# A change to a kernel

A Trainium2 kernel in raw Bass. Each change is traced through the code before it is run; then its result is given, and at the end why.

## The inputs

From the reference program:

~~~python
D_MODEL = 1024
BATCH = 1
SEQ = 256
DEPTH = 2
DEC_BATCH = 1
DEC_SEQ = 64
PAST_LEN = 128
CHUNK = 64
H_A = 4
DK_A = 128
DV_A = 128
CONV_W = 4
H_B = 4
DH_B = 64
BAND_CHUNKS = 8
REL_CLIP = 128
H_C = 4
DK_C = 64
DV_C = 64
ROPE_BASE = 10000.0
D_FF = 2816
EPS = 1e-6
NEG_INF = -1e30
MIX_A = H_A * DV_A
MIX_B = H_B * DH_B
MIX_C = H_C * DV_C
MIX = MIX_A + MIX_B + MIX_C
CONV_DIM = 2 * H_A * DK_A + H_A * DV_A
BAND = BAND_CHUNKS * CHUNK
IN_SIZES = (CONV_DIM, MIX_A, H_A, H_A, MIX_B, MIX_B, MIX_B, H_C * DK_C, H_C * DK_C, MIX_C, MIX_C)
IN_COLS = sum(IN_SIZES)
kernel_name = "hybrid_streaming_encoder_step"
_drawn_inputs = setup_inputs
def setup_inputs(seed: int = 0) -> dict:
    key = jax.random.key(seed)
    ks = jax.random.split(key, 32)
    f32 = jnp.float32
    nrm = lambda k, shape, scale: jax.random.normal(k, shape, f32) * scale
    band_len = min(BAND, PAST_LEN)
    dt = jnp.exp(jax.random.uniform(ks[20], (DEPTH, H_A), f32, math.log(1e-3), math.log(1e-1)))
    return {
        "x_prompt": nrm(ks[0], (BATCH, SEQ, D_MODEL), 1.0),
        "x_sample": nrm(ks[1], (DEC_BATCH, DEC_SEQ, D_MODEL), 1.0),
        "state_gdn": nrm(ks[2], (DEPTH, DEC_BATCH, H_A, DK_A, DV_A), DK_A ** -0.5),
        "state_conv": nrm(ks[3], (DEPTH, DEC_BATCH, CONV_W - 1, CONV_DIM), 1.0),
        "cache_band_k": nrm(ks[4], (DEPTH, DEC_BATCH, band_len, H_B, DH_B), 1.0),
        "cache_band_v": nrm(ks[5], (DEPTH, DEC_BATCH, band_len, H_B, DH_B), 1.0),
        "state_ret": nrm(ks[6], (DEPTH, DEC_BATCH, H_C, DK_C, DV_C), 0.5),
        "norm_ffn1": 1.0 + nrm(ks[7], (DEPTH, D_MODEL), 0.02),
        "w_ffn1_gate": nrm(ks[8], (DEPTH, D_MODEL, D_FF), D_MODEL ** -0.5),
        "w_ffn1_up": nrm(ks[9], (DEPTH, D_MODEL, D_FF), D_MODEL ** -0.5),
        "w_ffn1_down": nrm(ks[10], (DEPTH, D_FF, D_MODEL), D_FF ** -0.5),
        "norm_mix": 1.0 + nrm(ks[11], (DEPTH, D_MODEL), 0.02),
        "w_in": nrm(ks[12], (DEPTH, D_MODEL, IN_COLS), D_MODEL ** -0.5),
        "conv_w": nrm(ks[13], (DEPTH, CONV_W, CONV_DIM), CONV_W ** -0.5),
        "a_log": jnp.log(jax.random.uniform(ks[14], (DEPTH, H_A), f32, 1.0, 16.0)),
        "dt_bias": dt + jnp.log(-jnp.expm1(-dt)),
        "gdn_norm": 1.0 + nrm(ks[15], (DEPTH, DV_A), 0.02),
        "rel_bias": nrm(ks[16], (DEPTH, H_B, 2 * REL_CLIP + 1), 0.1),
        "w_out": nrm(ks[17], (DEPTH, MIX, D_MODEL), MIX ** -0.5),
        "norm_ffn2": 1.0 + nrm(ks[18], (DEPTH, D_MODEL), 0.02),
        "w_ffn2_gate": nrm(ks[19], (DEPTH, D_MODEL, D_FF), D_MODEL ** -0.5),
        "w_ffn2_up": nrm(ks[21], (DEPTH, D_MODEL, D_FF), D_MODEL ** -0.5),
        "w_ffn2_down": nrm(ks[22], (DEPTH, D_FF, D_MODEL), D_FF ** -0.5),
        "norm_final": 1.0 + nrm(ks[23], (D_MODEL,), 0.02),
    }
def setup_inputs(seed=0):
    import zlib
    import numpy as np
    out = dict(_drawn_inputs(seed))
    spreads = {}
    factors = {'norm_ffn1': 3.756,
     'gdn_norm': 22.617,
     'rel_bias': 23.104,
     'norm_ffn2': 5.332,
     'norm_final': 8.48,
     'cache_band_k': 3.996,
     'cache_band_v': 3.036}
    for name, (base, spread) in spreads.items():
        noise = np.random.default_rng([zlib.crc32(name.encode()), seed]).standard_normal(out[name].shape)
        drawn = base * np.exp(spread * noise) if base else spread * noise
        out[name] = jnp.asarray(drawn.astype(out[name].dtype))
    for name, factor in factors.items():
        out[name] = (out[name] * factor).astype(out[name].dtype)
    return out
~~~

## The kernel

This version passes the check below. Parts that the changes do not touch are left out, as marked.

~~~python
from contextlib import ExitStack
import math
import numpy as np
import concourse.bass as bass
from concourse import mybir
F32 = mybir.dt.float32
F32R = mybir.dt.float32r
ACT = mybir.ActivationFunctionType
ALU = mybir.AluOpType
AX_X = mybir.AxisListType.X
P = 128
DEPTH, D_MODEL, D_FF = 2, 1024, 2816
SEQ, DEC = 256, 64
T = SEQ + DEC
PAST = 128
EPS = 1e-6
NEG = -1e30
KD = D_MODEL // P
KF = D_FF // P
NJ = KF // 2
H = 4
CONV_W, CONV_DIM = 4, 1536
CB = CONV_DIM // P
# ... lines 24 to 26 left out
PAD = CONV_W - 1
UPW = PAD + SEQ + PAD + DEC
CW = UPW - PAD
TILES = [(0, 0, 128), (128, 128, 128), (256, 256 + PAD, 64)]
LN_EXP = "natural_log_exp_and_others"
RAW, SPLIT = 3, 2
# ... lines 33 to 41 left out
BUFFERS = ("vb", "kt", "aT", "Vt", "U", "Us", "Vn", "Ysb", "lm")
# ... lines 43 to 52 left out
PARTS = 4
HB, QB = 64, 32
LEVELS = {t: [s for s in (2, 4, 8, 16, 32, 64) if s < L] for t, (_, _, L) in enumerate(TILES)}
def work(text):
    return [tuple(int(x) if x.isdigit() else x for x in word.split(":")) for word in text.split()]
PE_WORK = work("""
# ... lines 59 to 93 stand in the diff
sl:4 sl:5 sl:6 sl:7 store:r2 store:g1 store:btok store:lc store:r1 store:g2
""")
def ranks(*orders):
# ... lines 97 to 99 left out
        for step in order:
            seen[step[0]] = seen.get(step[0], 0) + 1
            out[step] = seen[step[0]]
    return out
RANK = ranks(PE_WORK, ACT_WORK, DVE_WORK, POOL_WORK)
# ... lines 105 to 111 stand in the diff
    for s in PE_WORK:
        if s == ("stat",):
            yield ("stat", 1)
        elif s[0] not in ("part", "proj", "tail"):
            yield s
    yield ("stat", 2)
# ... lines 118 to 126 left out
    if u == U_IN + TAIL:
        return KD * QB
    return DOWN_K * P if any(u0 + 2 * NJ <= u < u0 + U_FFN for u0 in (U_FFN1, U_FFN2)) else SLOT
# ... lines 130 to 137 stand in the diff
    i = np.arange(P)
    f = np.float32
    parts = {}
# ... lines 141 to 147 stand in the diff
    parts["block_ident"] = (j == q).astype(f)
    parts["level1"] = ((j // 2 == q // 2) & (j % 2 == 0) & (q % 2 == 1)).astype(f)
    for s in (2, 4, 8, 16):
        parts[f"below{s}"] = ((j // (2 * s) == q // (2 * s)) & (j // s % 2 == 1) & (q // s % 2 == 0)).astype(f)
    parts["mean64"] = (i[:, None] // 64 == i[None, :] // 64).astype(f) / f(64)
# ... lines 153 to 164 left out
    for L in (128, 64):
        parts[f"gk{L}"] = (np.exp(lg[None, :] * (L - 1.0 - i[:, None])) * 0.125).astype(f)
        parts[f"gl{L}"] = np.stack([np.exp(lg[2 * b + i // 64] * L) for b in range(2)], 1).astype(f)
    at, n = {}, 0
    for k, v in parts.items():
        at[k] = (n, v.shape[1])
        n += v.shape[1]
    return np.concatenate(list(parts.values()), 1), at
def build(nc, x_prompt, x_sample, state_gdn, state_conv, cache_k, cache_v, state_ret, norm_ffn1, w_g1, w_u1, w_d1,
          norm_mix, w_in, conv_w, a_log, dt_bias, gdn_norm, rel_bias, w_out, norm_ffn2, w_g2, w_u2, w_d2,
          norm_final, consts, y_prompt, y_sample, p_gdn, p_conv, p_k, p_v, p_ret, s_gdn, s_conv, s_k, s_v, s_ret):
    _, CAT = constants()
    ctx = ExitStack()
    with ctx:
        def sb(name, shape, dt=F32):
            return ctx.enter_context(nc.sbuf_tensor(name, shape, dt))
        def sem(name):
            return ctx.enter_context(nc.semaphore(name))
# ... lines 183 to 193 left out
        tmp = sb("tmp", [P, 8, CW])
        rstd = sb("rstd", [P, T])
        par_all = sb("par_all", [P, DEPTH, NPAR])
        bias = sb("bias", [P, H, 256])
        ck = sb("ck", [P, 256])
        cv = sb("cv", [P, 256])
# ... lines 200 to 206 left out
        with ExitStack() as ffn:
            act_hi = ffn.enter_context(nc.sbuf_tensor("act_hi", [P, KF, T], F32R))
            act_lo = ffn.enter_context(nc.sbuf_tensor("act_lo", [P, KF, T], F32R))
            gs = ffn.enter_context(nc.sbuf_tensor("gs", [P, 2, T], F32))
# ... lines 211 to 219 left out
        with ExitStack() as mixed:
            mixed.enter_context(nc.sbuf_tensor("q_rows", [P, 4 * CW + 8], F32))
            o_hi = mixed.enter_context(nc.sbuf_tensor("o_hi", [P, KD, T], F32R))
        qkv = sb("qkv", [P, CB, CW])
# ... lines 224 to 229 left out
        gc = sb("gc", [P, 2, T])
        lastc = sb("lastc", [P, 2, PAD, CB])
        lastr = sb("lastr", [2 * PAD * CB, P])
# ... lines 233 to 239 stand in the diff
        B = []
        for t in range(2):
# ... lines 242 to 250 left out
        B[2].update({n: sb(f"{n}2", [P, H, DEC])[:, :, :] for n in ("U", "lm", "aT", "Ysb")}, Us=B[0]["Us"],
                    Vt=square(B[2]["Vn"], H * DEC, DEC))
# ... lines 253 to 259 left out
        eD = [None, B[1]["Us"], square(early, H * P + H * DEC, DEC)]
# ... lines 261 to 266 left out
        def joined(Vn):
            return square(Vn, H * DEC, DEC)[0:HB]
# ... lines 269 to 274 stand in the diff
        pR = sb("pR", [P, 2, 64])
        oC = sb("oC", [P, 2, T])
        mx = sb("mx", [P, 3, 3, 2])
        pT0 = sb("pT", [P, 512])
        pT = [pT0, B[2]["kt"].rearrange("p h v -> p (h v)")]
        btk = sb("btk", [P, 3, 256])
        btv = sb("btv", [P, 3, 256])
        kcT = ck[:, :].rearrange("p (b t) -> p b t", b=2)
        ctk, ctv = ck, cv
# ... lines 284 to 286 left out
        psum = ctx.enter_context(nc.psum_tensor("psum", [P, 8, 512], F32))
        def C(name, rows=P, cols=None):
            at, n = CAT[name]
            return cst[0:rows, at:at + (cols or n)]
# ... lines 291 to 310 left out
            def S(name, n):
                return marks[name], layer * PER_LAYER[name] + n
# ... lines 313 to 325 left out
        def small(key):
            return psum[:, 4 + USE[key][0], :]
        def banks_of(layer):
# ... lines 329 to 335 left out
            def fill(ins, key):
                ins.then_inc(filled[USE[key][0]], 1)
            def wait_filled(eng, key):
                k, n = use(key)
                eng.wait_ge(filled[k], n + 1)
            def wait_drained(eng, key):
                k, n = use(key)
                eng.wait_ge(drained[k], n + 1)
            return open_bank, fill, wait_filled, wait_drained
        class Engine:
# ... lines 346 to 352 left out
            def do(self, ins, name=None):
                if name is None:
                    self.done += 1
                    ins.then_inc(self.step, 1)
                    self.eng.wait_ge(self.step, self.done)
                    return
                self.counts[name] = self.counts.get(name, 0) + 1
                ins.then_inc(marks[name], 1)
                self.eng.wait_ge(marks[name], self.counts[name])
            def drain(self, ins, key):
                k, n = USE[key]
                ins.then_inc(drained[k], 1)
                self.eng.wait_ge(drained[k], self.layer * BANK_USES[k] + n + 1)
# ... lines 366 to 385 left out
        def _(sp):
            def load(layer, u, src):
                sp.wait_ge(lo_done, layer * UNITS + u + 1)
                n = src.shape[1] * src.shape[2]
                dst = raw[:, u % RAW, 0:n].rearrange("p (k c) -> p k c", k=src.shape[1])
# ... lines 391 to 418 left out
        def _(pool):
# ... lines 420 to 426 left out
                return pool.tensor_tensor(spare[:, n:n + 1], C("eps"), C("eps"), ALU.add)
# ... lines 428 to 436 left out
            for layer in range(DEPTH):
                S = marks_of(layer)
                open_bank, fill, wait_filled, wait_drained = banks_of(layer)
# ... lines 440 to 462 left out
                me.do(pool.tensor_scalar(row[:, 0:P], C("ones", H), row[:, P:P + 1], None, ALU.mult))
# ... lines 464 to 481 left out
                for step in POOL_WORK:
# ... lines 483 to 497 left out
                    elif kind == "ug":
                        L = TILES[t][2]
                        ug = B[t]["Us"]
                        pool.wait_ge(*S("gates_done", 1))
                        me.do(pool.memset(B[t]["Vt"][0:L, :, 0:L], 0.0))
                        if t == 2:
                            wait_filled(pool, ("D", 0))
                            ug = square(ug, 0, DEC)
# ... lines 506 to 551 left out
        def _(pe):
            def products(layer, u, i, nk, nb, hi, lo, banks, k0=0, start=True, stop=True, before=None, slot=None):
# ... lines 554 to 558 left out
                for k in range(nk):
                    if before:
                        before(k)
                    for b in range(nb):
                        out = psum[:, banks[b], 0:T]
                        at = k * width + b * P
# ... lines 565 to 644 left out
            keys_ready = max(RANK["silu", 2], RANK["silu", 3])
# ... lines 646 to 665 left out
            for layer in range(DEPTH):
                S = marks_of(layer)
                open_bank, fill, wait_filled, wait_drained = banks_of(layer)
# ... lines 669 to 676 left out
                for step in PE_WORK:
                    kind, t = step[0], (step[1] if len(step) > 1 else None)
                    if kind == "part":
                        part, s = step[2], slot_of(U_IN + t)
                        nb, parts, ks = 2, PARTS, KD // PARTS
# ... lines 682 to 687 left out
                        for k in range(part * ks, part * ks + ks):
# ... lines 689 to 692 left out
                            for b in range(nb):
                                out = psum[:, 2 - 2 * (t % 2) + b, 0:T]
                                at = (k * nb + b) * P
# ... lines 696 to 710 left out
                    if kind == "proj":
                        at = step[2]
# ... lines 713 to 732 left out
                    if kind in PER_TILE:
                        c0, p0, L = TILES[t]
                        vb, kt, aT, Vt, U, Us, Vn, Ysb, lm = map(B[t].get, BUFFERS)
                        ug, vn = Us if t < 2 else square(Us, 0, DEC), vn_of[t]
# ... lines 737 to 741 left out
                    if kind in ("sA", "sB"):
                        b = t // 2
                    if kind == "ba":
                        pe.wait_ge(*S("unit_out", RANK["out", TAIL]))
                        for n, (c0, _, L) in enumerate(TILES):
# ... lines 747 to 755 stand in the diff
                            mm = pe.matmul(bank[0:L, H * n:H * n + H], C("utri", L, L), gt[0:L, G, n, :],
                                           start=True, stop=True)
                        fill(mm, step)
                    elif kind == "vt":
                        pe.wait_ge(*S("silu_done", max(RANK["silu", 4], RANK["silu", 5])))
                        for h in range(H):
                            mm = turn(bank[0:L, h * P:(h + 1) * P], qkv[:, 2 * H + h, p0:p0 + L])
                        fill(mm, step)
                    elif kind == "D":
                        pe.wait_ge(*S("spread", RANK["ug", t]))
                        fill(pe.matmul(bank[:, 0:H * L].rearrange("p (h l) -> p h l", h=H), C("ones", L),
                                       ug[0:L, :, 0:L], start=True, stop=True), step)
                    elif kind == "G":
# ... lines 769 to 776 stand in the diff
                        for h in range(H):
                            mm = turn(bank[0:L, h * P:(h + 1) * P], k(h))
                        fill(mm, step)
                    elif kind == "Y":
                        s = step[2]
                        if s == LEVELS[t][0]:
                            pe.wait_ge(*S("tri_done", RANK["W", t]))
                        else:
                            wait_drained(pe, ("Z", t, s // 2))
# ... lines 786 to 834 left out
                    elif kind == "o":
                        wait_drained(pe, ("vn", t))
                        wait_drained(pe, ("QK", t))
                        if t:
                            pe.wait_ge(*S("qs_done", RANK["qs", t]))
                        if t == 1:
                            wait_drained(pe, ("Su", 0))
# ... lines 842 to 844 left out
                        for h in range(H):
                            mm = pe.matmul(bank[:, h * L:(h + 1) * L], vn[0:L, h, :], aT[0:L, h, 0:L],
                                           start=t == 0, stop=t == 0 or h == H - 1)
                        fill(mm, step)
                    elif kind == "Su":
                        wait_drained(pe, ("kt", t))
# ... lines 851 to 857 stand in the diff
                        for b in range(2):
                            turn(bank[0:L, b * P:(b + 1) * P], bk[:, b, c0:c0 + L])
                            mm = turn(bank[0:L, 256 + b * P:256 + (b + 1) * P], bv[:, b, c0:c0 + L])
                        fill(mm, step)
# ... lines 862 to 866 left out
                    elif kind == "lc":
                        pe.wait_ge(*S("last_kept", 6))
# ... lines 869 to 871 left out
                    elif kind == "sA":
                        pe.wait_ge(*S("unit_out", max(RANK["out", UNIT_OF[x, 0]] for x in ("kb", "qb"))))
# ... lines 874 to 980 left out
        def _(act):
# ... lines 982 to 993 left out
            def split_hi_half(layer, u, c, me):
# ... lines 995 to 1001 left out
                if c == 0 and u != U_IN + TAIL:
                    me.do(ins, "hi_half")
# ... lines 1004 to 1011 stand in the diff
            def squares(k, n, ins_done):
                ins_done(A(tmp[:, k:k + n, 0:T], xT[:, k:k + n, :], ACT.Square))
# ... lines 1014 to 1115 left out
            for layer in range(DEPTH):
                S = marks_of(layer)
                open_bank, fill, wait_filled, wait_drained = banks_of(layer)
# ... lines 1119 to 1122 left out
                table = LN_EXP
                for step in ACT_WORK:
                    kind, t = step[0], (step[1] if len(step) > 1 else None)
                    if kind in PER_TILE:
                        c0, p0, L = TILES[t]
                        vb, kt, aT, Vt, U, Us, Vn, Ysb, lm = map(B[t].get, BUFFERS)
                        wide = lambda x: x[:, 0:H * L].rearrange("p (h l) -> p h l", h=H)
                        flat = lambda x: x[:, 0:H * HB].rearrange("p (h l) -> p h l", h=H)
                        compact = lambda x, a=0: x[:, a * H * QB:(a + 1) * H * QB].rearrange("p (h l) -> p h l", h=H)
                        Wt, Wn = both(Vn, L)
# ... lines 1133 to 1139 stand in the diff
                        split_hi_half(layer, U_IN + t, step[2], me)
                    elif kind == "hx":
                        u = U_OUT + 2
                        act.wait_ge(landed[u % RAW], (layer * (UNITS // RAW) + u // RAW + 1) * 16)
                        for used in (("vn", 1), ("o", 1), ("Su", 1)):
# ... lines 1145 to 1149 left out
                    elif kind == "tap":
                        slot = 2 * (CONV_POS[t] % 2)
                        act.wait_ge(*S("unit_out", RANK["out", UNIT_OF["conv", t]]))
                        act.wait_ge(*S("state_kept", RANK["pad", t]))
                        for c in range(2):
                            b = 2 * t + c
                            me.do(A(qkv[:, b, :], up[:, slot + c, 0:CW], ACT.Copy, scale=column(layer, R_CONV + b)),
                                  "tap0_done" if c else None)
# ... lines 1158 to 1167 stand in the diff
                            act.wait_ge(*S("rope_done", RANK["rotv", 0]))
                        x = (bq, bk)[t]
                        for r in range(0, P, 64):
                            me.do(A(rsc[r:r + 32, :, :], x[r + 32:r + 64, :, :], ACT.Copy, scale=-1.0))
                            me.do(A(rsc[r + 32:r + 64, :, :], x[r:r + 32, :, :], ACT.Copy), "swapped" if r else None)
                    elif kind == "gx":
                        act.wait_ge(*S("gates_in", 1))
# ... lines 1175 to 1190 stand in the diff
                    elif kind == "eD":
                        key = ("D", t)
                        wait_filled(act, key)
                        me.do(A(edl[:, t, :], wide(small(key))[:, :, L - 1], ACT.Exp))
                        me.do(A(eD[t], wide(small(key)), ACT.Exp), "eD_done")
                    elif kind == "lm":
# ... lines 1197 to 1200 left out
                    elif kind == "kn":
                        act.wait_ge(*S("ss_done", 3))
# ... lines 1203 to 1242 left out
                    elif kind == "vnv":
# ... lines 1244 to 1250 left out
                        me.drain(A(vn[0:L, :, :].rearrange("p h v -> p (h v)"), small(key)[0:L, :], ACT.Copy,
                                   scale=-1.0 if t else 1.0), key)
                    elif kind == "osq":
# ... lines 1254 to 1256 left out
                        if t:
                            wait_filled(act, ("on", t - 1))
                        me.do(A(qkv[:, 0:H, p0:p0 + L], wide(small(key)), ACT.Copy))
                        me.drain(A(osq[:, 0:H * L], small(key)[:, 0:H * L], ACT.Square), key)
                    elif kind == "Suv":
                        key = ("Su", t)
                        wait_filled(act, key)
                        me.drain(A(pS[:, :, :].rearrange("p h v -> p (h v)"), small(key)[:, :], ACT.Copy), key)
                    elif kind == "rno":
                        key = ("on", t)
# ... lines 1267 to 1273 stand in the diff
                        me.do(A(btk[0:L, t, :], small(key)[0:L, 0:256], ACT.Copy))
                        me.drain(A(btv[0:L, t, :], small(key)[0:L, 256:512], ACT.Copy), key)
                    elif kind == "bkv":
                        key = ("bkc",)
                        wait_filled(act, key)
                        me.drain(A(kcT[:, :, :].rearrange("p b t -> p (b t)"), small(key)[:, 0:256], ACT.Copy), key)
                    elif kind == "lcv":
                        key = ("lc",)
                        wait_filled(act, key)
                        me.drain(A(lastr[:, :], small(key)[0:2 * PAD * CB, 0:P], ACT.Copy), key)
                    elif kind == "ex":
                        p, i = t // 2, t % 2
                        act.wait_ge(*S("maxima", RANK["mx", p]))
# ... lines 1287 to 1289 left out
                    elif kind == "pTv":
                        key = ("pT", t)
                        wait_filled(act, key)
                        if t >= 2:
                            wait_filled(act, ("oB", 0))
                        me.do(A(pT[t % 2][:, 0:448], small(key)[:, 0:448], ACT.Copy))
                        me.drain(A(pT[t % 2][0:DEC, 448:512], small(key)[0:DEC, 448:512], ACT.Copy), key)
# ... lines 1297 to 1303 stand in the diff
                        me.do(A(z[:, :, :], z[:, :, :], ACT.Silu), "z_done")
                    elif kind == "gs":
                        act.wait_ge(*S("unit_out", RANK["out", UNIT_OF["gc", 0]]))
                        me.do(A(gc[:, :, :], gc[:, :, :], ACT.Silu), "gc_done")
                    elif kind == "oCv":
                        key = ("oC", t)
                        wait_filled(act, key)
                        wait_filled(act, ("pT", H - 1))
                        me.drain(A(oC[:, :, c0:c0 + L], small(key)[:, 0:256].rearrange("p (b l) -> p b l", b=2)[:, :, 0:L],
# ... lines 1313 to 1319 stand in the diff
                        wait_filled(act, key)
                        if t:
                            act.wait_ge(*S("qs_done", RANK["qs", 1]))
                        else:
                            wait_drained(act, ("Z", 1, HB))
                        rsqrt(cn[t][:, 0:T], small(key)[:, 0:T], 1.0, me, key, "cn_done")
                    elif kind == "sh":
                        k = SPLIT_ORDER[t]
                        for n in range(3):
                            wait_filled(act, ("vt", n))
                        if t >= 4:
                            for n in range(3):
                                wait_filled(act, ("kt", n))
# ... lines 1333 to 1364 left out
        def _(dve):
# ... lines 1366 to 1376 left out
            def split_lo_half(layer, u, c, me):
# ... lines 1378 to 1384 left out
                if u == U_IN + TAIL:
                    gains = par_all[:, layer, R_MIX:R_MIX + KD][:, :, None].to_broadcast([P, KD, QB])
                    ins = V.tensor_tensor(wt[:, :, :], wt[:, :, :], gains, ALU.mult)
                else:
                    ins = V.tensor_tensor(wlo[:, s, cols], raw[:, u % RAW, cols], whi[:, s, cols].bitcast(F32), ALU.subtract)
# ... lines 1390 to 1456 left out
            def first_lo_part(k):
                done, value = (first_hi, k + 1) if k < KD - 1 else (hi_done, 1)
                dve.wait_ge(done, value)
                part = slice(k * 256, k * 256 + 256)
# ... lines 1461 to 1478 left out
            for layer in range(DEPTH):
                S = marks_of(layer)
                open_bank, fill, wait_filled, wait_drained = banks_of(layer)
# ... lines 1482 to 1495 left out
                for step in DVE_WORK:
                    kind, t = step[0], (step[1] if len(step) > 1 else None)
                    if kind in PER_TILE:
                        c0, p0, L = TILES[t]
                        vb, kt, aT, Vt, U, Us, Vn, Ysb, lm = map(B[t].get, BUFFERS)
# ... lines 1501 to 1508 left out
                    elif kind == "lx":
# ... lines 1510 to 1512 left out
                        for k0, k1, rows in LO3:
                            cols = slice(k0 * 2 * P, k1 * 2 * P)
                            ins = V.tensor_tensor(rows[:, 0:(k1 - k0) * 2 * P], raw[:, u % RAW, cols],
# ... lines 1516 to 1521 left out
                    elif kind == "out":
# ... lines 1523 to 1526 left out
                        src = psum[:, 2 - 2 * (t % 2):4 - 2 * (t % 2), 0:T]
# ... lines 1528 to 1536 left out
                            me.do(V.tensor_tensor(baT[:, :], src[:, 0, :], rstd[:, :], ALU.mult), "unit_out")
                        else:
                            if what == "z":
                                dve.wait_ge(*S("last_kept", 6))
                                dst = z[:, 2 * i:2 * i + 2, :]
                            else:
                                dst = dict(qb=bq, kb=bk, vb=bv, qc=bq, kc=bk, vc=bv, gc=gc)[what][:, :, :]
# ... lines 1544 to 1550 left out
                            me.do(V.tensor_tensor(dst, src, rows_of(2), ALU.mult), "unit_out")
# ... lines 1552 to 1571 left out
                        me.do(V.tensor_tensor(gt[:, AX:AX + 2], gt[:, AX:AX + 2], gt[:, GX:GX + 2], ALU.max), "gates_in")
                    elif kind == "g2":
                        dve.wait_ge(*S("gates_act", 1))
# ... lines 1575 to 1577 left out
                    elif kind == "ndc":
                        key = ("dcol",)
                        wait_filled(dve, key)
                        bank = small(key)
                        me.do(V.tensor_scalar(gt[:, NDR, 0:2], bank[:, 0:8].rearrange("p (t h) -> p t h", h=H), -1.0, None,
# ... lines 1583 to 1592 stand in the diff
                            dve.wait_ge(*S("eD_done", RANK["eD", t]))
                        wait_filled(dve, key)
                        for h in range(H):
                            ins = V.scalar_tensor_tensor(lm[0:L, h, 0:L], small(key)[0:L, h * L:(h + 1) * L],
                                                         gt[0:L, ND, t, h:h + 1], C("future", L, L), ALU.add, ALU.add)
                            me.drain(ins, key) if h == H - 1 else me.do(ins)
                    elif kind == "kd":
                        wait_filled(dve, ("G", t))
                        for h in range(H):
                            me.do(V.scalar_tensor_tensor(U[0:L, h, 0:L], small(("G", t))[0:L, h * L:(h + 1) * L], 1.0,
                                                         C("ident", L, L), ALU.mult, ALU.mult,
                                                         accum_out=gt[0:L, KS, t, h:h + 1]),
                                  "ss_done" if h == H - 1 else None)
# ... lines 1606 to 1616 left out
                    elif kind == "y":
                        s, key = step[2], ("Y", t, step[2])
                        wait_filled(dve, key)
                        me.drain(V.tensor_tensor(square(Ysb, 0, QB)[0:L], compact(small(key)[0:L]),
                                                 blocks(f"below{s}", slice(0, L)), ALU.mult), key)
                    elif kind == "z":
                        s, key = step[2], ("Z", t, step[2])
                        wait_filled(dve, key)
                        if s == HB:
                            me.drain(V.tensor_scalar(Vt[0:HB, :, HB:P], flat(small(key)[0:HB]), -1.0, None, ALU.mult), key)
                        else:
                            turned, plain = halves(Vn, L)
                            me.do(V.tensor_tensor(plain, plain, small(key)[0:L, 0:H * QB], ALU.subtract))
                            me.drain(V.transpose(turned, plain), key)
                    elif kind == "aT":
                        key = ("QK", t)
                        dve.wait_ge(*S("lm_done", RANK["lm", t]))
                        wait_filled(dve, key)
# ... lines 1635 to 1640 stand in the diff
                    elif kind == "kSv":
                        key = ("kS", t)
                        wait_filled(dve, key)
                        wait_drained(dve, ("vt", t))
                        dve.wait_ge(*S("ed_done", 1))
                        for h in range(H):
                            ins = V.scalar_tensor_tensor(vb[0:L, h, :], small(key)[0:L, h * P:(h + 1) * P],
                                                         gt[0:L, ED, t, h:h + 1], vb[0:L, h, :], ALU.mult, ALU.subtract)
                            me.drain(ins, key) if h == H - 1 else me.do(ins)
                    elif kind == "Suv":
# ... lines 1651 to 1653 left out
                        wait_filled(dve, ("kS", t))
                        wait_filled(dve, ("o", t))
                        for h in range(H):
                            ins = V.scalar_tensor_tensor(state[:, h, :], state[:, h, :], edl[:, t, h:h + 1],
# ... lines 1658 to 1664 left out
                    elif kind == "zg":
                        dve.wait_ge(*S("z_done", 1))
                        dst = tmp[:, 0:H, c0:c0 + L]
                        me.do(V.scalar_tensor_tensor(dst, dst, column(layer, R_GDN), z[:, :, c0:c0 + L], ALU.mult,
                                                     ALU.mult), "gated")
                    elif kind == "sAv":
# ... lines 1671 to 1678 left out
                        me.drain(V.scalar_tensor_tensor(rows[:, P:384], bank[:, P:384], 0.125, bias[:, t, :], ALU.mult,
                                                        ALU.add), key)
                    elif kind == "sBv":
                        key = ("sB", t)
                        if t >= 2:
                            wait_filled(dve, ("pT", t - 2))
                        dve.wait_ge(*S("bias_masked", 1))
                        wait_filled(dve, key)
                        me.drain(V.scalar_tensor_tensor(prob[0:DEC, t % 2, 384:576], small(key)[0:DEC, 0:192], 0.125,
                                                        bias[0:DEC, t, 0:192], ALU.mult, ALU.add), key)
                    elif kind in ("mx", "pr"):
                        parts = ((P, 0, P), (P, P, 384), (DEC, 384, 576))
                        if kind == "mx":
                            for n, (rows, a, b) in enumerate(parts):
# ... lines 1693 to 1699 stand in the diff
                                                  mx[0:rows, 2, n, :][:, :, None].to_broadcast([rows, 2, b - a]), ALU.mult),
                                  "probs" if n == 2 else None)
                    elif kind == "rotv":
                        x = (bq, bk)[t]
                        wave = lambda name: C(name)[:, None, :].to_broadcast([P, 2, T])
                        dve.wait_ge(*S("swapped", RANK["swap", t]))
# ... lines 1706 to 1708 left out
                    elif kind == "ctv":
                        key = ("ctok", t)
                        wait_filled(dve, key)
                        if t:
                            wait_filled(dve, ("oC", t - 1))
                            wait_filled(dve, ("R", t - 1))
# ... lines 1715 to 1721 left out
                    elif kind in ("cqv", "cqw"):
# ... lines 1723 to 1726 left out
                        at, _ = CAT["dmask0"]
# ... lines 1728 to 1733 left out
                    elif kind == "qd":
                        wait_filled(dve, ("cqx", t))
                        at, _ = CAT["gq0"]
# ... lines 1737 to 1739 left out
                    elif kind == "Rv":
# ... lines 1741 to 1745 left out
                        else:
                            wait_filled(dve, ("oC", t))
                            for b in range(2):
                                ins = V.scalar_tensor_tensor(rstate[:, b, :], rstate[:, b, :], C(f"gl{L}")[:, b:b + 1],
# ... lines 1750 to 1796 left out
        args.append(nc.dram_tensor(name, a.shape, mybir.dt.from_np(a.dtype), kind="ExternalInput").ap())
# ... lines 1798 to 1802 left out
~~~

## The check

Each version is built for the chip and then run in the instruction-level simulator with its race detector on. The run must end, and the outputs must be finite and agree with the reference within bounds. A version can fail by a data race, a semaphore race, a deadlock, NaN or inf, wrong values, a read of memory that it has not written, or a refusal by the build. The simulator fills memory that was never written with NaN and refuses most reads of bytes that still belong to an earlier tile.

## Change 1, to the kernel above

~~~diff
--- before.py
+++ after.py
@@ -59,35 +59,34 @@
 part:0:0 part:0:1 stat part:0:2 bkc part:0:3 part:1:0 part:1:1 part:1:2 part:1:3 tail part:3:0 ba part:3:1 part:3:2
 part:3:3 part:4:0 sB:0 sB:1 sA:0 sA:1 part:4:1 part:4:2 part:4:3 part:5:0 dcol part:5:1 part:5:2 part:5:3 part:6:0
 part:6:1 D:1 D:0 part:6:2 part:6:3 part:7:0 part:7:1 btok:0 part:7:2 pT:0 pT:1 part:7:3 D:2 part:8:0 part:8:1 part:8:2
-part:8:3 G:2 btok:1 G:1 G:0 part:9:0 part:9:1 ss:0 btok:2 oB:0 part:9:2 Y:2:2 Y:0:2 part:9:3 Z:0:2 Z:2:2 Y:1:2 ss:1
-part:10:0 sB:2 sB:3 sA:2 sA:3 Y:2:4 Y:0:4 Z:1:2 part:10:1 kt:0 part:10:2 Z:0:4 Y:1:4 Z:2:4 part:10:3 part:11:0 ss:2
-part:11:1 ss:3 pT:2 pT:3 Y:0:8 Z:1:4 part:11:2 QK:2 part:11:3 Y:2:8 Y:1:8 oB:1 Z:0:8 QK:0 part:12:0 part:12:1 Z:1:8
-Y:0:16 Z:2:8 part:12:2 QK:1 part:12:3 Z:0:16 Y:1:16 part:13:0 Y:2:16 Z:1:16 Y:0:32 Y:1:32 Z:0:32 Z:2:16 part:13:1
-part:13:2 part:13:3 ctok:0 cqk:0 cqx:0 part:14:0 Z:1:32 Y:2:32 oC:0 Y:0:64 Y:1:64 part:14:1 cqk:1 cqx:1 Z:1:64 Z:0:64
-R:0 part:14:2 ctok:1 vt:0 part:14:3 vt:2 vn:0 oC:1 Su:0 vt:1 o:0 R:1 kS:1 part:15:0 on:0 lc vn:1 part:15:1 ctok:2
-part:15:2 part:15:3 cqk:2 cqx:2 o:1 kS:2 oC:2 Z:2:32 on:1 proj:0:0 cm:0 cm:1 vn:2 proj:1:0 cv:0 cv:1 proj:0:1 o:2
-proj:1:1 kt:1 kt:2 on:2 R:2 proj:0:2 proj:1:2 proj:0:3 proj:1:3 Su:1 proj:1:4 proj:0:4 proj:0:5 proj:0:6 proj:1:5
-proj:1:6 proj:0:7 proj:1:7 Su:2
+part:8:3 G:2 btok:1 G:1 G:0 part:9:0 part:9:1 btok:2 oB:0 part:9:2 Y:2:2 Y:0:2 part:9:3 Z:0:2 Z:2:2 Y:1:2 part:10:0
+sB:2 sB:3 sA:2 sA:3 Y:2:4 Y:0:4 Z:1:2 part:10:1 kt:0 part:10:2 Z:0:4 Y:1:4 Z:2:4 part:10:3 part:11:0 part:11:1 pT:2
+pT:3 Y:0:8 Z:1:4 part:11:2 QK:2 part:11:3 Y:2:8 Y:1:8 oB:1 Z:0:8 QK:0 part:12:0 part:12:1 Z:1:8 Y:0:16 Z:2:8 part:12:2
+QK:1 part:12:3 Z:0:16 Y:1:16 part:13:0 Y:2:16 Z:1:16 Y:0:32 Y:1:32 Z:0:32 Z:2:16 part:13:1 part:13:2 part:13:3 ctok:0
+cqk:0 cqx:0 part:14:0 Z:1:32 Y:2:32 oC:0 Y:0:64 Y:1:64 part:14:1 cqk:1 cqx:1 Z:1:64 Z:0:64 R:0 part:14:2 ctok:1 vt:0
+part:14:3 vt:2 vn:0 oC:1 Su:0 vt:1 o:0 R:1 kS:1 part:15:0 on:0 lc vn:1 part:15:1 ctok:2 part:15:2 part:15:3 cqk:2
+cqx:2 o:1 kS:2 oC:2 Z:2:32 on:1 proj:0:0 cm:0 cm:1 vn:2 proj:1:0 cv:0 cv:1 proj:0:1 o:2 proj:1:1 kt:1 kt:2 on:2 R:2
+proj:0:2 proj:1:2 proj:0:3 proj:1:3 Su:1 proj:1:4 proj:0:4 proj:0:5 proj:0:6 proj:1:5 proj:1:6 proj:0:7 proj:1:7 Su:2
 """)
 ACT_WORK = work("""
 hi:1:0 hi:1:1 hi:2:0 rstd hi:3:0 hi:3:1 hi:4:0 bkv hi:4:1 hi:5:0 tap:2 hi:5:1 gx silu:2 hi:6:0 tap:3 hi:6:1 ex:0 ex:1
-silu:3 hi:7:0 eD:1 hi:7:1 hi:8:0 tap:0 btv:0 pTv:0 pTv:1 hi:8:1 eD:2 hi:9:0 silu:0 kn lm:1 tap:1 hi:9:1 lm:2 sq:0
-btv:1 lm:0 btv:2 oBv:0 rn:0 hi:10:0 hi:10:1 tap:4 ed rn:1 silu:1 hi:11:0 ex:2 ex:3 hi:11:1 ktv:0 sq:1 rn:2 hi:12:0
-rn:3 pTv:2 pTv:3 hi:12:1 swap:0 hi:13:0 hi:13:1 oBv:1 tap:5 swap:1 y:0:32 silu:4 z:0:32 hi:14:0 hi:14:1 y:1:32 as:1
-as:0 z:1:32 hi:15:0 y:2:32 y:0:64 y:1:64 oCv:0 silu:5 vtv:0 as:2 hi:15:1 vtv:2 vnv:0 oCv:1 hi:16:0 Suv:0 sh:0 vtv:1
-osq:0 sh:1 rno:0 hi:16:1 lcv gs vnv:1 hi:17:0 hi:17:1 osq:1 zs oCv:2 z:2:32 rno:1 csq:0 csq:1 vnv:2 crn:0 crn:1 sh:2
-osq:2 sh:3 rno:2 ktv:1 sh:4 sh:5 sh:6 sh:7 ktv:2 hx
+silu:3 hi:7:0 eD:1 hi:7:1 hi:8:0 tap:0 btv:0 pTv:0 pTv:1 hi:8:1 eD:2 hi:9:0 silu:0 kn lm:1 tap:1 hi:9:1 lm:2 btv:1
+lm:0 btv:2 oBv:0 hi:10:0 hi:10:1 tap:4 ed silu:1 qq:0 qq:1 hi:11:0 ex:2 ex:3 hi:11:1 ktv:0 hi:12:0 pTv:2 pTv:3 hi:12:1
+swap:0 hi:13:0 hi:13:1 oBv:1 tap:5 swap:1 y:0:32 silu:4 z:0:32 hi:14:0 hi:14:1 y:1:32 as:1 as:0 z:1:32 hi:15:0 y:2:32
+y:0:64 y:1:64 oCv:0 silu:5 vtv:0 as:2 hi:15:1 vtv:2 vnv:0 oCv:1 hi:16:0 Suv:0 sh:0 vtv:1 osq:0 sh:1 qq:2 rno:0 hi:16:1
+lcv gs vnv:1 hi:17:0 hi:17:1 osq:1 zs oCv:2 z:2:32 rno:1 csq:0 csq:1 vnv:2 crn:0 crn:1 sh:2 osq:2 sh:3 rno:2 ktv:1
+sh:4 sh:5 sh:6 sh:7 ktv:2 hx
 """)
 DVE_WORK = work("""
 lo:1:0 lo:1:1 out:0 lo:2:0 lo:3:0 lo:3:1 out:1 out:2 lo:4:0 g1 lo:4:1 out:3 lo:5:0 conv:2:0 conv:2:1 sBv:0 sBv:1 sAv:0
 sAv:1 g2 mx:0 out:4 lo:5:1 conv:3:1 lo:6:0 conv:3:0 lo:6:1 pr:0 ndc lo:7:0 out:5 lmx:0 out:6 lo:7:1 lmx:1 lo:8:0
-conv:0:0 conv:0:1 out:7 lo:8:1 lmx:2 kd:2 kd:1 kd:0 lo:9:0 lo:9:1 U:1 U:0 U:2 W:1 W:2 W:0 nk:0 y:2:2 conv:1:0 y:0:2
-out:8 lo:10:0 z:0:2 conv:1:1 z:2:2 y:1:2 nk:1 lo:10:1 sBv:2 sBv:3 sAv:2 sAv:3 lo:11:0 y:2:4 z:1:2 y:0:4 mx:1 z:0:4
-out:9 z:2:4 lo:11:1 y:1:4 conv:4:0 nk:2 nk:3 pr:1 y:0:8 z:1:4 out:10 aT:2 lo:12:0 y:2:8 conv:4:1 z:0:8 y:1:8 aT:0
-out:11 lo:12:1 y:0:16 z:1:8 lo:13:0 z:2:8 rotv:0 z:0:16 y:1:16 aT:1 out:12 y:2:16 z:1:16 lo:13:1 conv:5:0 rotv:1
-lo:14:0 out:13 z:2:16 cqv:0 cqw:0 ctv:0 lo:14:1 conv:5:1 cqv:1 qd:1 cqw:1 z:0:64 z:1:64 lo:15:0 ctv:1 Rv:0 lo:15:1
-kSv:1 Rv:1 qs:1 lo:16:0 lo:16:1 ctv:2 out:14 qs:2 qd:2 cqw:2 cqv:2 out:15 lo:17:0 og:0 kSv:2 lo:17:1 cmv:0 cmv:1 cg:0
-gg:0 cg:1 og:1 gg:1 zg:0 zg:1 og:2 zg:2 Rv:2 Suv:1 lx res:0 Suv:2
+conv:0:0 conv:0:1 out:7 lo:8:1 lmx:2 kd:2 kd:1 kd:0 lo:9:0 lo:9:1 U:1 U:0 U:2 W:1 W:2 W:0 y:2:2 conv:1:0 y:0:2 out:8
+lo:10:0 z:0:2 conv:1:1 z:2:2 y:1:2 lo:10:1 sBv:2 sBv:3 sAv:2 sAv:3 lo:11:0 y:2:4 z:1:2 y:0:4 mx:1 z:0:4 out:9 z:2:4
+lo:11:1 y:1:4 conv:4:0 pr:1 y:0:8 z:1:4 out:10 aT:2 lo:12:0 y:2:8 conv:4:1 z:0:8 y:1:8 aT:0 out:11 lo:12:1 y:0:16
+z:1:8 lo:13:0 z:2:8 rotv:0 z:0:16 y:1:16 aT:1 out:12 y:2:16 z:1:16 lo:13:1 conv:5:0 rotv:1 lo:14:0 out:13 z:2:16 cqv:0
+cqw:0 ctv:0 lo:14:1 conv:5:1 cqv:1 qd:1 cqw:1 z:0:64 z:1:64 lo:15:0 ctv:1 Rv:0 lo:15:1 kSv:1 Rv:1 qs:1 lo:16:0 oq:0
+lo:16:1 ctv:2 out:14 qd:2 cqw:2 cqv:2 out:15 lo:17:0 qs:2 og:0 kSv:2 lo:17:1 oq:1 cmv:0 cmv:1 cg:0 gg:0 cg:1 og:1 gg:1
+zg:0 zg:1 oq:2 og:2 zg:2 Rv:2 Suv:1 lx res:0 Suv:2
 """)
 POOL_WORK = work("""
 pad:2 pad:3 ug:1 pad:0 ug:0 last:3 pad:1 last:2 last:0 ug:2 pad:4 last:1 pad:5 last:4 sl:0 last:5 sl:1 sl:2 sl:3
@@ -105,7 +104,7 @@
 SPLIT_ORDER = (4, 5, 6, 7, 0, 1, 2, 3)
 LO_SLOT = {4: 6, 5: 7, 6: 0, 7: 1, 0: 2, 1: 3, 2: 4, 3: 5}
 PER_TILE = ("vt", "D", "G", "QK", "kt", "Y", "Z", "kS", "vn", "o", "Su", "on", "btok", "ctok", "cqk", "cqx", "oC", "R",
-            "eD", "lm", "y", "as", "ktv", "vtv", "vnv", "osq", "Suv", "rno", "btv", "oCv", "ug",
+            "eD", "lm", "y", "as", "ktv", "vtv", "vnv", "qq", "oq", "osq", "Suv", "rno", "btv", "oCv", "ug",
             "lmx", "kd", "U", "W", "z", "aT", "qs", "kSv", "og", "zg", "ctv", "cqv", "cqw", "qd", "Rv")
 def small_uses():
     yield ("stat", 0)
@@ -130,8 +129,8 @@
 PER_LAYER = dict(hh_f1=8, hl_f1=8, sq_f1=0, sum_f1=0, hh_mix=8, hl_mix=8, sq_mix=8, sum_mix=7, hh_f2=8, hl_f2=8, sq_f2=4,
                  sum_f2=4, o_hi_done=8, o_lo_done=8, rstd_done=3, gate_normed=22, gate_silu=22, gate_scaled=22,
                  product=22, act_hi_done=22, act_lo_done=22, x_ffn1=8, x_out=4, x_ffn2=8, hi_half=16, lo_half=16,
-                 unit_out=16, pads_zero=1, state_kept=6, tap0_done=6, conv_done=12, last_kept=6, silu_done=6, sq2_done=2,
-                 rn_done=4, qk_normed=4, ss_done=3, kn_done=1, gates_in=1, gates_act=1, gates_done=1, nd_done=1, ed_done=1, spread=3, eD_done=2,
+                 unit_out=16, pads_zero=1, state_kept=6, tap0_done=6, conv_done=12, last_kept=6, silu_done=6,
+                 qq_done=3, oq_done=3, ss_done=3, kn_done=1, gates_in=1, gates_act=1, gates_done=1, nd_done=1, ed_done=1, spread=3, eD_done=2,
                  lm_done=3, tri_done=3, assembled=3, qs_done=2, gn_done=3, rno_used=3, z_done=1, gated=3, maxima=2, exps=4, probs=2,
                  rope_done=2, swapped=2, qd_done=2, oc_sq=2, cn_done=2, gc_done=1, c_gated=2, bias_masked=1)
 def constants():
@@ -141,7 +140,7 @@
     parts["ident"] = np.eye(P, dtype=f)
     parts["ones"] = np.ones((P, P), f)
     parts["eps"] = np.full((P, 1), EPS, f)
-    parts["qscale"] = np.full((P, 1), -0.5 * math.log(128.0), f)
+    parts["qeps"] = np.full((P, 1), P * EPS * EPS, f)
     parts["utri"] = (i[:, None] <= i[None, :]).astype(f)
     parts["future"] = np.where(i[:, None] <= i[None, :], 0, NEG).astype(f)
     j, q = i[:, None] % QB, i[None, 0:QB]
@@ -233,7 +232,7 @@
         bac = sb("bac", [P, 3, 8])
         gt = sb("gt", [P, 13, 3, H])
         GX, AX, RX, G, NDR, ND, ED, KS, KL, KN = 0, 2, 4, 6, 7, 8, 9, 10, 11, 12
-        rn = sb("rn", [P, 2, CW])
+        qsq = sb("qsq", [P, H * P])
         edl = sb("edl", [P, 3, H])
         def square(buf, at=0, n=P):
             return buf.rearrange("p h l -> p (h l)")[:, at:at + H * n].rearrange("p (h l) -> p h l", h=H)
@@ -269,6 +268,7 @@
         def quarters(L):
             return [slice(QB * c, QB * c + QB) for c in range(L // QB)]
         vn_of = [B[0]["U"], B[0]["U"], square(B[1]["U"])]
+        squares_of = [qsq[:, 0:H * P], tmp[:, 6:8, :].rearrange("p k t -> p (k t)")[:, 0:H * P], qsq[:, 0:H * DEC]]
         osq, rno = (B[0][n].rearrange("p h l -> p (h l)") for n in ("Us", "Vn"))
         cn = [B[1][n].rearrange("p h l -> p (h l)") for n in ("Vn", "Us")]
         pS = sb("pS", [P, H, P])
@@ -747,9 +747,6 @@
                             mm = pe.matmul(bank[0:L, 8 * n:8 * n + 8], baT[:, c0:c0 + L], C("block_ident")[:, 0:8],
                                            start=True, stop=True)
                         fill(mm, step)
-                    elif kind == "ss":
-                        pe.wait_ge(*S("sq2_done", RANK["sq", t // 2]))
-                        fill(pe.matmul(bank[:, 0:CW], C("ones"), tmp[:, (t + 4) % 8, :], start=True, stop=True), step)
                     elif kind == "dcol":
                         pe.wait_ge(*S("gates_done", 1))
                         for n, (_, _, L) in enumerate(TILES):
@@ -769,8 +766,7 @@
                         pe.wait_ge(*S("silu_done", keys_ready))
                         heads(step, L, L, k, k)
                     elif kind == "QK":
-                        pe.wait_ge(*S("silu_done", keys_ready))
-                        pe.wait_ge(*S("qk_normed", H))
+                        pe.wait_ge(*S("silu_done", max(RANK["silu", n] for n in range(4))))
                         heads(step, L, L, k, q)
                     elif kind == "kt":
                         pe.wait_ge(*S("silu_done", keys_ready))
@@ -851,7 +847,7 @@
                         wait_drained(pe, ("vn", t))
                         heads(step, P, P, lambda h: kt[0:L, h, :], lambda h: vn[0:L, h, :])
                     elif kind == "on":
-                        wait_drained(pe, ("o", t))
+                        pe.wait_ge(*S("oq_done", RANK["oq", t]))
                         fill(pe.matmul(bank[:, 0:H * L], C("ones"), osq[:, 0:H * L], start=True, stop=True), step)
                     elif kind == "btok":
                         pe.wait_ge(*S("unit_out", max(RANK["out", UNIT_OF[x, 0]] for x in ("kb", "vb"))))
@@ -1004,8 +1000,8 @@
                 else:
                     ins.then_inc(hi_done, 1)
                     act.wait_ge(hi_done, layer * UNITS + u + 1)
-            def rsqrt(dst, src, scale, me, key, name, extra=0.0):
-                me.drain(A(dst, src, ACT.Ln, bias=C("eps"), scale=scale), key)
+            def rsqrt(dst, src, scale, me, key, name, extra=0.0, eps="eps"):
+                me.drain(A(dst, src, ACT.Ln, bias=C(eps), scale=scale), key)
                 me.do(A(dst, dst, ACT.Exp, bias=extra, scale=-0.5), name)
             def scaled_hi(layer, norm, k, dst, ins_done):
                 ins_done(A(dst[:, k, :], xT[:, k, :], ACT.Copy, scale=column(layer, G_ROW[norm] + k)))
@@ -1133,7 +1129,7 @@
                         vn = vn_of[t]
                     if kind in ("silu", "zs", "gs"):
                         table = "silu"
-                    elif kind in ("rstd", "rn", "gx", "ed", "eD", "lm", "rno", "ex", "crn") and table != LN_EXP:
+                    elif kind in ("rstd", "gx", "ed", "eD", "lm", "rno", "ex", "crn") and table != LN_EXP:
                         act.preload_act_table_set(LN_EXP)
                         table = LN_EXP
                     if kind == "hi":
@@ -1158,10 +1154,13 @@
                     elif kind == "silu":
                         act.wait_ge(*S("conv_done", convs_done(t)))
                         me.do(A(qkv[:, 2 * t:2 * t + 2, :], qkv[:, 2 * t:2 * t + 2, :], ACT.Silu), "silu_done")
-                    elif kind == "sq":
-                        at = (2 * t + 4) % 8
-                        wait_filled(act, ("stat", 1))
-                        me.do(A(tmp[:, at:at + 2, :], qkv[:, 2 * t:2 * t + 2, :], ACT.Square), "sq2_done")
+                    elif kind == "qq":
+                        if t == 1:
+                            wait_filled(act, ("stat", 1))
+                        elif t == 2:
+                            act.wait_ge(*S("oq_done", RANK["oq", 0]))
+                        me.do(A(squares_of[t].rearrange("p (h l) -> p h l", h=H), qkv[:, 0:H, p0:p0 + L], ACT.Square,
+                                scale=math.sqrt(P * P * EPS)), "qq_done")
                     elif kind == "swap":
                         act.wait_ge(*S("unit_out", RANK["out", UNIT_OF[("qc", "kc")[t], 0]]))
                         if t:
@@ -1175,16 +1174,6 @@
                         me.do(A(gt[:, AX:AX + 2], gt[:, AX:AX + 2], ACT.Exp, scale=-1.0))
                         me.do(A(ea[:, :], ea[:, :], ACT.Exp))
                         me.do(A(gt[:, AX:AX + 2], gt[:, AX:AX + 2], ACT.Ln, bias=C("ones")[:, 0:1]), "gates_act")
-                    elif kind == "rn":
-                        key, at = ("ss", t), (RANK[step] - 1) % 2
-                        wait_filled(act, key)
-                        if RANK[step] > 2:
-                            act.wait_ge(*S("qk_normed", RANK[step] - 2))
-                        me.drain(A(rn[:, at, :], small(key)[:, 0:CW], ACT.Ln, bias=C("eps")), key)
-                        if t < H:
-                            me.do(A(rn[:, at, :], rn[:, at, :], ACT.Exp, bias=C("qscale"), scale=-0.5), "rn_done")
-                        else:
-                            me.do(A(rn[:, at, :], rn[:, at, :], ACT.Exp, scale=-0.5), "rn_done")
                     elif kind == "ed":
                         act.wait_ge(*S("nd_done", 1))
                         me.do(A(gt[:, ED], gt[:, NDR], ACT.Exp, scale=-1.0), "ed_done")
@@ -1267,7 +1256,7 @@
                         wait_filled(act, key)
                         if t:
                             act.wait_ge(*S("rno_used", RANK["og", t - 1]))
-                        rsqrt(rno[:, 0:H * L], small(key)[:, 0:H * L], 1.0 / P, me, key, "gn_done")
+                        rsqrt(rno[:, 0:H * L], small(key)[:, 0:H * L], 1.0 / P, me, key, "gn_done", eps="qeps")
                     elif kind == "btv":
                         key = ("btok", t)
                         wait_filled(act, key)
@@ -1297,7 +1286,7 @@
                     elif kind == "oBv":
                         key = ("oB", t)
                         wait_filled(act, key)
-                        wait_filled(act, ("ss", t))
+                        wait_filled(act, ("stat", 1))
                         me.drain(A(tmp[:, 4 + t, 0:T], small(key)[:, 0:T], ACT.Copy), key)
                     elif kind == "zs":
                         act.wait_ge(*S("unit_out", max(RANK["out", UNIT_OF["z", n]] for n in range(2))))
@@ -1313,7 +1302,7 @@
                                    ACT.Copy), key)
                     elif kind == "csq":
                         wait_drained(act, ("cm", t))
-                        wait_filled(act, ("ss", 2 + t))
+                        act.wait_ge(*S("oq_done", RANK["oq", 1]))
                         me.do(A(tmp[:, 6 + t, 0:T], oC[:, t, :], ACT.Square), "oc_sq")
                     elif kind == "crn":
                         key = ("cv", t)
@@ -1583,10 +1572,10 @@
                                               ALU.mult))
                         me.drain(V.tensor_scalar(gt[0:DEC, NDR, 2], bank[0:DEC, 8:12], -1.0, None, ALU.mult), key)
                         me.do(V.tensor_tensor(gt[:, ND], gt[:, NDR], gt[:, AX], ALU.subtract), "nd_done")
-                    elif kind == "nk":
-                        at = (RANK["rn", t] - 1) % 2
-                        dve.wait_ge(*S("rn_done", RANK["rn", t]))
-                        me.do(V.tensor_tensor(qkv[:, t, :], qkv[:, t, :], rn[:, at, :], ALU.mult), "qk_normed")
+                    elif kind == "oq":
+                        dve.wait_ge(*S("qq_done", RANK["qq", t]))
+                        wait_drained(dve, ("o", t))
+                        me.do(V.tensor_tensor(osq[:, 0:H * L], osq[:, 0:H * L], squares_of[t], ALU.add), "oq_done")
                     elif kind == "lmx":
                         key = ("D", t)
                         if t:
@@ -1635,6 +1624,7 @@
                         me.drain(V.tensor_tensor(aT[0:L, :, 0:L], wide(small(key))[0:L], lm[0:L, :, 0:L], ALU.mult), key)
                     elif kind == "qs":
                         wait_filled(dve, ("QK", t))
+                        dve.wait_ge(*S("qq_done", RANK["qq", t]))
                         dve.wait_ge(*S("eD_done", RANK["eD", t]))
                         q = qkv[:, 0:H, p0:p0 + L]
                         me.do(V.tensor_tensor(q, q, eD[t][:, :, 0:L], ALU.mult), "qs_done")
@@ -1693,7 +1683,7 @@
                                 me.do(V.tensor_reduce(mx[0:rows, 0, n, :], prob[0:rows, :, a:b], AX_X, ALU.max))
                             me.do(V.tensor_scalar(mx[:, 0, :, :], mx[:, 0, :, :], -1.0, None, ALU.mult), "maxima")
                             continue
-                        dve.wait_ge(*S("exps", RANK["ex", 2 * t + 1]))
+                        dve.wait_ge(*S("exps", max(RANK["ex", 2 * t + i] for i in range(2))))
                         me.do(V.reciprocal(mx[:, 2, :, :], mx[:, 1, :, :]))
                         for n, (rows, a, b) in enumerate(parts):
                             me.do(V.tensor_tensor(prob[0:rows, :, a:b], prob[0:rows, :, a:b],
~~~

### Trace

1. Hunks in order.
- Work lists: PE loses `ss:0..3`. ACT loses `sq:0..1` and `rn:0..3`, and gains `qq:0 qq:1` after `silu:1` and `qq:2` after `sh:1`. DVE loses `nk:0..3` and gains `oq:0..2`; `qs:2` moves behind `out:15 lo:17:0`.
- `PER_TILE` gains `qq`, `oq`. `PER_LAYER` loses `sq2_done`, `rn_done`, `qk_normed` and gains `qq_done=3`, `oq_done=3`.
- Constant `qscale` becomes `qeps`.
- `rn` [P,2,CW] becomes `qsq` [P,512]; `squares_of` uses `qsq` and `tmp[:,6:8]`.
- PE: `ss` is gone, `QK` waits four silus, `on` waits `oq_done`.
- ACT: `rsqrt` takes an eps name; `qq` replaces `sq`; `rn` goes; `rno` uses `qeps`; `oBv` waits `stat` 1; `csq` waits `oq` 1.
- DVE: `oq` replaces `nk`; `qs` waits `qq_done`; `pr` waits a max.

2. Is the algebra the same? Before, q was scaled by r = exp(-0.5·(ln(S+EPS)+ln 128)), S being the sum of q² over 128 partitions, so 1/r² = 128(S+EPS). The output is linear in q through both `aT` and the scaled q, so o = r·o'. Then o/sqrt(mean(o²)+EPS) equals o'/sqrt(mean(o'²)+128·EPS·S+128·EPS²). `qeps` is P·EPS·EPS, the last term. `qq` squares q with scale sqrt(P·P·EPS)=0.128, giving P²·EPS·q²; the ones matmul sums it and `rno` scales by 1/P, leaving 128·EPS·S. It matches. `qeps` is 1.28e-10, a normal fp32 value, so Ln gets a positive input.

3. Does something else read the normalised q? `QK` uses it through `q`, `qs` scales it, and `osq` overwrites it with the raw output. That output later meets `rno`, which carries r. The old `nk` ran for t=0..3, the four q heads only; keys lie at blocks 4..7 and have `kn` and `kd`. The state update uses keys and values. No q factor leaks there.

4. `QK` wait: silu ranks on ACT are 2→1, 3→2, 0→3, 1→4, so the max is 4. `silu_done` reaches 4 after `silu:1`, covering blocks 0..7. Closed.

5. Do the squares see q before it is changed? ACT waits on its mark after `silu:1`, so `qq:0` and `qq:1` read finished data. `qs:1` and `qs:2` wait `S("qq_done", RANK["qq", t])`, 2 and 3. Tile 0 has no `qs`. `osq:t` overwrites the same columns, but `qq:t` is earlier on ACT and has been waited by `me.do`. Columns are 0..127, 128..255 and 259..322; CW is 323, so the last fits.

6. Shapes. `squares_of[0]` is 512 wide, `[1]` is 512 out of 646 in two adjacent rows of tmp, `[2]` is 256. They match `osq[:, 0:H*L]` for L=128,128,64. All are fp32 SBUF starting at partition 0, so `oq` has both inputs in one quadrant; the Trainium skill's page on the Vector engine warns only about different ones.

7. `qsq` reuse: `qq:0` writes 512 columns, `oq:0` reads them, `qq:2` rewrites 256 after `oq_done` 1. In the next layer `qq:0` follows `oq:2` through `on:2`, `rno:2`, `og:2` and the output path. Size is 2048 bytes against 2584, so space shrinks.

8. tmp rows 6 and 7: `qq:1` waits `stat` 1, whose matmul reads the sum of the mixer squares. They now live until `oq:1`. The next printed writer, `csq`, waits `oq_done` for `oq:1`, rank 2, and covers both rows. `oBv` writes rows 4 and 5, no longer used by `sq`; `stat` 1 covers their older readers. `zg` and `og` stay in rows 0..3. Left-out users of rows 6 and 7 cannot be seen.

9. `osq` buffer: ACT `osq:t` writes it and then signals drained `("o",t)`. `oq:t` waits exactly that, adds in place and signals `oq_done`. `on:t` waits that. The next `osq` waits `("on", t-1)` filled. RAW and WAR are both closed by completion increments.

10. Does the first output chain deadlock? `oq:0` on DVE stands before `lo:16:1`. It needs `osq:0`, which on ACT follows `hi:16:0 Suv:0 sh:0 vtv:1`, all before `hi:16:1`. `o:0` is filled before `on:0` on PE. `qq:2` waits `oq:0`, which needs no later ACT work. `rno:0` then needs `on:0`. `lo:16:1` gets `hi:16:1` after that. No cycle.

11. `qs:2` now follows `lo:17:0`. That needs `hi:17:0`, behind `gs` and `vnv:1`. `gs` needs the gc unit, and `out:14` and `out:15` precede on DVE; `vnv:1` needs `kSv:1`, earlier. Of the `qs` steps, `o:1` needs only `qs:1`. `o:2` is far later on PE. Closed.

12. Middle and last `oq`: `oq:1` comes after `kSv:2` and `lo:17:1`; `osq:1` needs `o:1` and `on:0`, both met. PE `cm:0` follows `on:1`, and `cmv:0` follows `oq:1`, consistent. `oq:2` stands after `gg:1` and `zg:1`; `osq:2` comes after `crn:1 sh:2` on ACT, needing `on:1` and `o:2`. `on:2` then runs, and `og:2` follows `oq:2`. Closed.

13. Small PSUM banks: four fewer uses per layer. The rotation code is left out; taking four banks in turn, new predecessors are: `Z:2:2` after `oB:0` (`oBv:0`, ahead of `hi:10:0`), `Y:2:4` after `sB:2`, `Z:1:2` after `sA:2`, `kt:0` after `sA:3`, `pT:2` after `kt:0`, `pT:3` after `Z:0:4`. DVE drains `sBv:2 sBv:3 sAv:2 sAv:3` before `y:2:4`, and `ktv:0` needs `kt:0` and stands behind `hi:11:1` and `ex:2`, which needs `mx:1`, already earlier. From `QK:2` on the predecessors are as before, since no `ss` use lies among the four before them. No cycle appears.

14. `eD[2]` lives in `early`, whose definition is left out, and its last read `qs:2` is now later than `qd:2 cqw:2 cqv:2`. Do those overwrite it? The printed guard for `eD[1]` is `crn` waiting `qs:1`. Nothing printed writes `eD[2]` between; it stays unseen.

15. Tables: Square already runs after `silu:5` in `osq:0` with no Ln between, so `qq` under the silu table is the same case. `ex:2` restores LN_EXP. The `pr` wait gives the same value, as `ex:2` precedes `ex:3`.

16. Overlay with the FFN buffers: `qsq` is last read by `oq:2`, and FFN2 depends on the projection, hence on `og:2`. `edl` and others shift; DVE finishes `Suv:2` before its FFN2 part. Stores are in unseen lines.

17. Weighing: no fault is found in the printed lines. The riskiest new access is `qq:1` holding tmp rows 6 and 7 until `oq:1`, closed by `act.wait_ge(*S("oq_done", RANK["oq", 1]))` in `csq`. The residual risk is the later `qs:2` against unseen users of `early`. The forecast is a pass.

Verdict before the run: it passes the check (chance of passing: 80 in 100).

### Result

The version passed the check.

## Why change 1 passed

A near version deadlocked:

~~~text
DeadlockException: Deadlock detected!
simulate(): machine quiescent with 15 timeline(s) still parked — deadlock:
  Core 0: DVE waits for ACT, ACT waits for DVE.
  The program has branches, so an instruction said to be still to come may never run.
  Core 0: DVE is stuck at I-11531 (TensorTensor, kernel.py:1378): hi_done (Sem103) is 54 and must be >= 55. ACT I-8850 (Activation, kernel.py:997) would add 1, but comes 5 instructions after I-8840, where ACT is stuck; 137 more instructions would add to it.
[cut]
~~~

From that version to this one:

~~~diff
--- before.py
+++ after.py
@@ -85,6 +85,6 @@
 lo:11:1 y:1:4 conv:4:0 pr:1 y:0:8 z:1:4 out:10 aT:2 lo:12:0 y:2:8 conv:4:1 z:0:8 y:1:8 aT:0 out:11 lo:12:1 y:0:16
 z:1:8 lo:13:0 z:2:8 rotv:0 z:0:16 y:1:16 aT:1 out:12 y:2:16 z:1:16 lo:13:1 conv:5:0 rotv:1 lo:14:0 out:13 z:2:16 cqv:0
-cqw:0 ctv:0 lo:14:1 conv:5:1 cqv:1 qd:1 cqw:1 z:0:64 z:1:64 lo:15:0 ctv:1 Rv:0 lo:15:1 kSv:1 Rv:1 qs:1 lo:16:0 lo:16:1
-oq:0 ctv:2 out:14 qd:2 cqw:2 cqv:2 out:15 lo:17:0 qs:2 og:0 kSv:2 lo:17:1 oq:1 cmv:0 cmv:1 cg:0 gg:0 cg:1 og:1 gg:1
+cqw:0 ctv:0 lo:14:1 conv:5:1 cqv:1 qd:1 cqw:1 z:0:64 z:1:64 lo:15:0 ctv:1 Rv:0 lo:15:1 kSv:1 Rv:1 qs:1 lo:16:0 oq:0
+lo:16:1 ctv:2 out:14 qd:2 cqw:2 cqv:2 out:15 lo:17:0 qs:2 og:0 kSv:2 lo:17:1 oq:1 cmv:0 cmv:1 cg:0 gg:0 cg:1 og:1 gg:1
 zg:0 zg:1 oq:2 og:2 zg:2 Rv:2 Suv:1 lx res:0 Suv:2
 """)
~~~

The change could most easily have broken in the crossing of ACT and DVE around tile 0's output. ACT runs `osq:0 sh:1 qq:2 rno:0 hi:16:1`. `qq:2` must wait for `oq:0`, because both use `qsq`: `act.wait_ge(*S("oq_done", RANK["oq", 0]))`. `rno:0` also needs `oq:0`, through `on:0`. The passing DVE list has `lo:16:0 oq:0`, then `lo:16:1`. So `oq:0` needs only `qq:0` and the drained `("o", 0)`, both signalled by earlier ACT work, and `hi:16:1` can follow.

The near version had `lo:16:0 lo:16:1`, then `oq:0`. DVE's `lo:16:1` wanted the half that `hi:16:1` writes. ACT could not reach it while `qq:2` waited for an `oq:0` queued behind `lo:16:1`. The message fits: DVE stands at a `TensorTensor` with `hi_done` 54 and 55 needed, and ACT's adding I-8850 comes 5 instructions after I-8840, where ACT is stuck. The two steps are likely `lo:16:1` and `qq:2`; the message does not name them, but the moved words leave little else.

The deciding rule comes from the code: each engine's steps are issued in list order with blocking waits, so a step must not stand before one that its own producer needs. The `qeps` algebra also holds: 128·EPS·S plus 128·EPS².

The trace in hindsight. The forecast was right. Step 10 decided it: it found that `oq:0` stands before `lo:16:1`, needs only earlier ACT work and releases `qq:2` and `rno:0`, which is the order that the near version broke. Steps 2, 5, 8 and 9 close the algebra, the squares, the tmp rows and the in-place add on printed lines. Step 13's list of new predecessors is wrong even under its own assumption of four banks in turn. `Z:2:2`, `Y:2:4`, `Z:1:2` and `kt:0` keep the predecessors that they had before. Of the listed ones only `pT:2` and `pT:3` change, and the list misses changed ones such as `btok:2` after `G:2`, `sB:2` after `Y:0:2` and `Z:1:4` after `Z:2:4`. The verdict did not turn on it. Step 13 also rested on an assumed four-bank rotation, step 14 on the unseen definition of `early`, and step 16 on an unprinted dependence of FFN2; step 8 left unseen users of rows 6 and 7. The pass settles those doubts for the checker, not for the chip.

To carry over. When a change adds waits in both directions between two engines whose steps run in fixed list order, place each new step against the existing hand-offs: here `oq:0` had to precede `lo:16:1`, because ACT's `qq:2` stands before `hi:16:1`.
